# A change to a kernel

A Trainium2 kernel in raw Bass. Each change is traced through the code before it is run; then its result is given, and at the end why.

## The inputs

From the reference program:

~~~python
D_MODEL = 1024
BATCH = 1
SEQ = 256
DEPTH = 2
MLA_HEADS = 6
MLA_NOPE = 64
MLA_ROPE = 32
MLA_V = 64
MLA_Q_RANK = 256
MLA_KV_RANK = 128
ATTN_Q_BLOCK = 128
RET_HEADS = 5
RET_DK = 64
RET_DV = 64
RET_CHUNK = 128
MOBA_HEADS = 5
MOBA_DH = 64
MOBA_BLOCK = 256
MOBA_TOPK = 3
MOBA_Q_CHUNK = 64
ROPE_THETA = 10000.0
LN_EPS = 1e-5
RMS_EPS = 1e-6
D_FF = 2816
N_EXPERTS = 8
TOP_K = 2
D_FF_EXPERT = 3584
DN_ALPHA = (2 * DEPTH) ** 0.25
DN_BETA = (8 * DEPTH) ** -0.25
W_MLA_OUT = MLA_HEADS * MLA_V
W_RET_OUT = RET_HEADS * RET_DV
W_MOBA_OUT = MOBA_HEADS * MOBA_DH
MIX_WIDTH = W_MLA_OUT + W_RET_OUT + W_MOBA_OUT
IN_SIZES = (MLA_Q_RANK, MLA_KV_RANK, MLA_ROPE,
            RET_HEADS * RET_DK, RET_HEADS * RET_DK, RET_HEADS * RET_DV, RET_HEADS * RET_DV,
            MOBA_HEADS * MOBA_DH, MOBA_HEADS * MOBA_DH, MOBA_HEADS * MOBA_DH)
D_IN = sum(IN_SIZES)
N_DENSE = (DEPTH + 1) // 2
N_MOE = DEPTH // 2
DEPTH_2 = 1
N_MEM = 256
D_MIX = D_MODEL
D_SGU = D_MIX // 2
def setup_inputs(seed=0):
    out = dict(first_inputs(seed))
    for name, value in second_inputs(seed + 1).items():
        if name != "x":
            out[name + "_2"] = value
    return out
def setup_inputs(seed=0):
    import zlib
    import numpy as np
    out = dict(_drawn_inputs(seed))
    spreads = {}
    factors = {'q_norm_g': 8.0,
     'kv_norm_g': 4.52,
     'beta_mla': 5.297,
     'beta_moba': 7.538,
     'ffn1_norm_2': 6.266,
     'mix_norm_2': 3.067,
     'sgu_ln_g_2': 8.0,
     'sgu_ln_b_2': 8.0,
     'out_norm_a_2': 5.529,
     'out_norm_b_2': 5.196,
     'cross_norm_2': 8.0,
     'mem_norm_2': 8.0,
     'ffn2_norm_2': 8.0,
     'final_norm_2': 2.755}
    for name, (base, spread) in spreads.items():
        noise = np.random.default_rng([zlib.crc32(name.encode()), seed]).standard_normal(out[name].shape)
        drawn = base * np.exp(spread * noise) if base else spread * noise
        out[name] = __import__('jax').numpy.asarray(drawn.astype(out[name].dtype))
    for name, factor in factors.items():
        out[name] = (out[name] * factor).astype(out[name].dtype)
    return out
~~~

## The kernel

This version passes the check below. Parts that the changes do not touch are left out, as marked.

~~~python
from contextlib import ExitStack
from math import lcm
import numpy as np
import concourse.bass as bass
from concourse import mybir
ALU = mybir.AluOpType
ACT = mybir.ActivationFunctionType
F32 = mybir.dt.float32
F32R = mybir.dt.float32r
I32 = mybir.dt.int32
AX = mybir.AxisListType.X
P = 128
T = 2
S = T * P
D = 1024
KD = D // P
CW = 2048
RAW = 6
SPLIT = 3
LEAD = SPLIT - 1
# ... lines 21 to 27 left out
RMS_EPS = 1e-6
MLA_H, NOPE, ROPE = 6, 64, 32
QD = NOPE + ROPE
RET_H = MOBA_H = 5
HD = 64
DIL_H = 8
# ... lines 34 to 40 stand in the diff
U_E = D_FFE // FU
U_MOE = NE * U_E
ROUNDS_E = 3 * U_E // RAW
GATHER_AT = (6, 9)
NEG = -1e30
PAIRS = ((("ret", 0), ("ret", 1)), (("ret", 2), ("ret", 3)), (("ret", 4), ("moba", 0)),
         (("moba", 1), ("moba", 2)), (("moba", 3), ("moba", 4)))
PAIR_OF = {head: (p, s) for p, pair in enumerate(PAIRS) for s, head in enumerate(pair)}
WORK = (list(PAIRS[0]) + [("mla", n) for n in range(MLA_H)] + list(PAIRS[1]) + list(PAIRS[2]) + list(PAIRS[3])
        + list(PAIRS[4]))
UNITS, UNIT_OF = [], []
for _head in WORK:
    _unit = ("mla", _head[1]) if _head[0] == "mla" else ("pair", PAIR_OF[_head][0])
    if _unit not in UNITS:
        UNITS.append(_unit)
# ... lines 56 to 66 stand in the diff
               ("tril", P), ("tri8", 64), ("ident", P)]
CONST_AT, CONST_W = {}, 0
for _name, _w in CONST_PARTS:
    CONST_AT[_name] = (CONST_W, CONST_W + _w)
    CONST_W += _w
COLS = {}
# ... lines 73 to 75 left out
    COLS[_name] = _n
    _n += _w
NCOL = _n
PROJ = [CW] * 2
def ffn_widths(units):
    return [CW] * (3 * units)
STREAM = []
# ... lines 83 to 89 stand in the diff
AT, WIDTH = {}, []
for _name, _ws in STREAM:
    AT[_name] = len(WIDTH)
    WIDTH += _ws
NCHUNK = len(WIDTH)
STREAM_LENGTH = [(_name, len(_ws)) for _name, _ws in STREAM]
LAYERS = range(DEPTH)
def _by_layer(*parts, skip=()):
# ... lines 98 to 104 stand in the diff
    "xt": [("emb", 4)] + _by_layer(("lat", 2), ("mix", KD), ("ln1_", 4), ("ln2_", 4), skip=("ln2_1",))
# ... lines 106 to 115 stand in the diff
    "resid": [(n, 4) for n in ("o0", "f0", "o1", "f1", "f2", "out2", "xo", "f3")],
}
for _k in ("s", "pt", "od", "o"):
    RAISED[_k] = [("at0", len(WORK)), ("at1", len(WORK)), ("dil", DIL_H)]
for _k in ("tq", "qk"):
    RAISED[_k] = [("at0", len(UNITS)), ("at1", len(UNITS)), ("dil", DIL_H)]
# ... lines 122 to 128 stand in the diff
def before(stage, kind):
    total = 0
    for name, count in RAISED[kind]:
# ... lines 132 to 135 left out
class Chunk:
    def __init__(self, base, it=0):
        self.raw = base % RAW
        self.split = base % SPLIT
        self.width = WIDTH[base]
        self.base = base
        self.n = base + LB * it
        self.landed = 16 * (base // RAW + 1) + (16 * (LB // RAW)) * it
def in_chunk(l, c):
    return AT[f"in{l}"] + c if c < 4 else AT[f"inb{l}"] + c - 4
# ... lines 146 to 150 left out
def program(nc, stream, x_in, mem_in, pos_in, consts, route_in, cols_in, rows_in, ws_in, out):
    with ExitStack() as ctx:
# ... lines 153 to 155 left out
        def sem(name):
            if name not in sems:
                sems[name] = ctx.enter_context(nc.semaphore(name))
            return sems[name]
        def at(stage, kind, count):
            if stage == "f1" and kind in UNIT_KINDS:
                return sem(f"f1_{kind}"), count
            return sem(kind), count + before(stage, kind)
# ... lines 164 to 176 left out
        whi = sb("whi", [P, SPLIT, CW], F32R)
        wlo = sb("wlo", [P, SPLIT, CW], F32R)
        x = sb("resid", [P, T, D])
        r = sb("r", [P, T, D])
        xth = sb("xth", [P, KD, S], F32R)
        xtl = sb("xtl", [P, KD, S], F32R)
# ... lines 183 to 193 left out
        cols = sb("cols", [P, NCOL])
# ... lines 195 to 199 left out
        ss = sb("ss", [P, 4])
        sd = sb("sd", [P, 4])
        rstd = sb("rstd", [P, 4])
# ... lines 203 to 211 left out
        ps = [ctx.enter_context(nc.psum_tensor(f"ps{b}", [P, 512], F32)) for b in range(8)]
# ... lines 213 to 215 left out
        ident = const("ident")
# ... lines 217 to 226 left out
        gated = r[:, :, :].rearrange("p t n -> p (t n)").rearrange("p (e t s) -> p e t s", e=NE, t=T)
# ... lines 228 to 234 left out
        def pair_columns(p, part, slot=0, heads=2):
# ... lines 236 to 240 left out
        used = sem("used")
        def f32(ap):
            return ap.bitcast(F32)
        block = ctx.enter_context(nc.Block())
        @block.sync
        def _(sp):
# ... lines 247 to 265 left out
        def _(pool):
            pool.memset(eps[:, 0:1], LN_EPS).then_inc(sem("eps_set"), 1)
            pool.memset(eps[:, 1:2], RMS_EPS).then_inc(sem("eps_set"), 1)
# ... lines 269 to 277 left out
            pool.dma_start(ident, consts[:, CONST_AT["ident"][0]:CONST_AT["ident"][1]]).then_inc(sem("ident_in"), 16)
            pool.dma_start(cols[:, :], cols_in).then_inc(sem("cols_in"), 16)
            pool.wait_ge(*at("emb", "x", 1))
            pool.dma_start(cst[:, 0:CONST_AT["ident"][0]], consts[:, 0:CONST_AT["ident"][0]]).then_inc(sem("const_in"), 16)
            pool.dma_start(posi[:, :], pos_in).then_inc(sem("pos_in"), 16)
            chained = [0]
            def link(ins):
                chained[0] += 1
                ins.then_inc(sem("pool_chain"), 1)
                pool.wait_ge(sem("pool_chain"), chained[0])
            def inverse_root(ready, dst, means, eps_value):
                pool.wait_ge(*ready)
                for a, b, src, scale in means:
                    m = pool.tensor_scalar(var[:, a:b], src, scale, eps_value, ALU.mult, ALU.add)
                link(m)
                pool.tensor_tensor(dst, var[:, means[0][0]:means[-1][1]], half[:, 0:means[-1][1] - means[0][0]],
                                   ALU.pow).then_inc(sem("rs"), 1)
            pool.wait_ge(sem("half_set"), 1)
# ... lines 296 to 303 stand in the diff
                    pool.wait_ge(*at("mix1", "x", T))
                    pool.dma_start(route, route_in.rearrange("p (n s) -> p n s", n=4)).then_inc(sem("route_in"), 16)
            rows(10, 1, ("ln2_1", "x"), T)
            pool.wait_ge(*at("ln2_1", "x", T))
# ... lines 308 to 316 left out
        def _(pe):
            def mm3(o, ah, al, bh, bl, start, stop):
                pe.matmul(o, ah, bh, start=start, stop=False, skip_group_check=True)
                pe.matmul(o, ah, bl, start=False, stop=False, skip_group_check=True)
                return pe.matmul(o, al, bh, start=False, stop=stop, skip_group_check=True)
            def chunk(c):
                pe.wait_ge(lo_done, c.n + 1)
            def split_done(stage, k):
                pe.wait_ge(*at(stage, "xt", (k // 2 + 1) * dict(RAISED["xt"])[stage] // (KD // 2)))
            def transpose_x(stage, src, kn=KD, banks=(0, 1, 2, 3)):
                for t in range(T):
                    pe.wait_ge(*at(stage, "x", t + 1))
                    for k in range(kn):
                        m = pe.transpose(ps[banks[k // 2]][:, (k % 2) * S + t * P:(k % 2) * S + (t + 1) * P],
                                         src[:, t, k * P:(k + 1) * P], ident)
                        if t == T - 1 and (k % 2 == 1 or k == kn - 1):
                            m.then_inc(sem("tr"), 1)
            def project(name, stage, ah, al, groups, kn, bank, ready, free, turned_in_course=None):
                n = AT[name]
                for g, (width, chunks) in enumerate(groups):
# ... lines 337 to 339 left out
                    for j in range(chunks):
# ... lines 341 to 343 left out
                        wh = whi[:, c.split, 0:per * width].rearrange("p (k n) -> p k n", k=per)
                        wl = wlo[:, c.split, 0:per * width].rearrange("p (k n) -> p k n", k=per)
                        for t in range(T):
                            if j == 0:
                                free(g, t)
                            for k in range(per):
                                kk = j * per + k
# ... lines 351 to 356 left out
                                m.then_inc(sem("pj"), 1)
                        m.then_inc(used, 1)
            def project_t(name, stage, ready, free):
                for g in range(2):
                    for j in range(2):
                        c = Chunk(AT[name] + 2 * g + j)
                        chunk(c)
                        wh = whi[:, c.split, :].rearrange("p (k n) -> p k n", k=4)
                        wl = wlo[:, c.split, :].rearrange("p (k n) -> p k n", k=4)
                        for q in range(4):
# ... lines 367 to 370 left out
                            for k in range(4):
                                kk = 4 * j + k
# ... lines 373 to 377 left out
                                m.then_inc(sem("pj"), 1)
                        m.then_inc(used, 1)
            def ffn(name, units, ready=None):
                first_chunk = AT[name]
                def gate_up(a, b, ready=None):
                    for j, c in enumerate((a, b)):
                        chunk(c)
                        wh = whi[:, c.split, :].rearrange("p (k n) -> p k n", k=4)
# ... lines 386 to 558 left out
                    pe.matmul(o[:, HD:2 * HD], pt[:, 2 * P:3 * P], v[1], start=False, stop=True).then_inc(sem("od"), 1)
# ... lines 560 to 568 left out
            def mixer(l, xt_stage):
                st, hd = f"in{l}", f"at{l}"
# ... lines 571 to 578 left out
                def in_part(g, j, t):
                    c = Chunk(in_chunk(l, 2 * g + j))
                    width = IN_WIDTHS[g]
# ... lines 582 to 585 left out
                    wh = whi[:, c.split, 0:4 * width].rearrange("p (k n) -> p k n", k=4)
                    wl = wlo[:, c.split, 0:4 * width].rearrange("p (k n) -> p k n", k=4)
                    for k in range(4):
                        kk = 4 * j + k
# ... lines 590 to 595 left out
                        m.then_inc(sem("pj"), 1)
                    if t == 1:
                        m.then_inc(used, 1)
                def latent(stage, width, ks, bank, free):
# ... lines 600 to 602 left out
                    wh = whi[:, c.split, 0:c.width].rearrange("p (k n) -> p k n", k=kn)
                    wl = wlo[:, c.split, 0:c.width].rearrange("p (k n) -> p k n", k=kn)
# ... lines 605 to 613 left out
                    m.then_inc(used, 1)
                def free_uq(t, part):
                    if (t, part) == (0, 0):
                        pe.wait_ge(*at(st, "ev1", 1))
                    elif (t, part) == (1, 0):
                        pe.wait_ge(*at(st, "ev0", 2))
                    elif (t, part) == (1, 1):
                        pe.wait_ge(*at(st, "ev1", 2))
                def turn_qk(i):
# ... lines 623 to 628 left out
                    else:
                        pe.wait_ge(*at(hd, "qk", u))
                    if kind == "mla":
                        pe.wait_ge(sem(f"rope{l}"), 1)
# ... lines 633 to 640 stand in the diff
                            m = pe.transpose(ps[B_TQ][0:src.shape[-1], s * S + t * P:s * S + (t + 1) * P], src, ident)
                    m.then_inc(sem("tq"), 1)
                def scores(i):
# ... lines 644 to 648 left out
                    pe.wait_ge(*at(hd, "qk", u + 1))
                    if i == 0:
                        pe.wait_ge(sem(f"kv{l}"), 1)
                    elif SOFT[i - 1]:
                        pe.wait_ge(*at(hd, "mx", soft_before(i)))
                    else:
                        pe.wait_ge(*at(hd, "pt", i))
# ... lines 656 to 662 left out
                def turn_p(i):
                    pe.wait_ge(*at(hd, "p", soft_before(i + 1)))
                    pe.wait_ge(*at(hd, "pt", i))
# ... lines 666 to 668 left out
                def outputs(i):
                    kind, n = WORK[i]
                    pt = probt[:, i % 2, :]
                    pe.wait_ge(*at(hd, "pt", i + 1))
                    if i >= 2:
                        pe.wait_ge(*at(hd, "o", i - 1))
# ... lines 675 to 682 left out
                    pe.matmul(o[:, HD:2 * HD], pt[:, 2 * P:3 * P], v[1], start=False, stop=True).then_inc(sem("od"), 1)
                def step(i):
                    if i < len(WORK):
                        turn_qk(i)
                    if 0 <= i - 3 < len(WORK) and SOFT[i - 3]:
                        outputs(i - 3)
                    if 0 <= i - 2 < len(WORK) and not SOFT[i - 2]:
                        outputs(i - 2)
                    if 0 <= i - 2 < len(WORK) and SOFT[i - 2]:
# ... lines 692 to 727 stand in the diff
                    in_part(1, j, t)
                transpose_x(f"lat{l}", h, kn=3, banks=(0, 1))
                in_part(1, 1, 1)
                pe.wait_ge(*at(f"lat{l}", "xt", 1))
                latent(f"uq{l}", 288, (0, 2), lambda t, part: UQ_BANKS[2 * t + part], free_uq)
                pe.wait_ge(*at(f"lat{l}", "xt", 2))
                latent(f"ukv{l}", 384, (2, 3), lambda t, part: 2 * t + part, lambda t, part: None)
# ... lines 735 to 757 stand in the diff
            for l in range(DEPTH):
                mixer(l, xt_stage)
                transpose_x(f"ln1_{l}", x)
                if l == 1:
# ... lines 762 to 769 left out
                    m.then_inc(used, 1)
# ... lines 771 to 858 left out
        def _(act):
            cursor = [0]
            chained = [0]
            def link(ins):
                chained[0] += 1
                ins.then_inc(sem("act_chain"), 1)
                act.wait_ge(sem("act_chain"), chained[0])
# ... lines 866 to 870 left out
            def advance(upto):
                while cursor[0] <= min(upto, NCHUNK - 1):
                    hi(Chunk(cursor[0]))
                    cursor[0] += 1
# ... lines 875 to 880 left out
                                       ACT.Copy).then_inc(sem("xh"), 1)
# ... lines 882 to 884 left out
                                       scale=cols[:, gain + k:gain + k + 1]).then_inc(sem("xh"), 1)
# ... lines 886 to 902 left out
                act.activation(dst, ps[bank][:, 0:width], func).then_inc(sem("ev0"), 1)
# ... lines 904 to 988 left out
            def dilated_heads(last):
                for i in range(DIL_H + 1):
                    if i < DIL_H:
                        act.wait_ge(*at("dil", "tq", i + 1))
                        act.activation(qkt[0:HD, i % 2, :], ps[i % 2][0:HD, :], ACT.Copy).then_inc(sem("qk"), 1)
# ... lines 994 to 997 left out
                    if i == GATING_ROOTS_AT:
# ... lines 999 to 1002 left out
                        act.activation(sd[:, 0:2], ss[:, 0:2], ACT.Sqrt, bias=eps[:, 1:2], scale=1.0 / 512).then_inc(
                            sem("sd"), 1)
            def mixer(l):
# ... lines 1006 to 1049 stand in the diff
                    evac_in(0, t)
                act.wait_ge(*at(st, "ev0", 1))
                act.wait_ge(*at(st, "ev1", 1))
# ... lines 1053 to 1059 left out
                for t in range(T):
                    for part in range(2):
                        if (t, part) == (1, 1):
                            act.wait_ge(used, AT[f"uq{l}"] + 1)
                        else:
                            act.wait_ge(sem("uq_done"), 3 * l + 2 * t + part + 1)
                        act.activation(qc[:, t, 3 * part:3 * part + 3, :],
# ... lines 1067 to 1081 stand in the diff
            split_x("emb")
# ... lines 1083 to 1089 stand in the diff
                    advance(AT["router"] + LEAD)
                    act.wait_ge(sem("rt_max"), 1)
                    for t in range(T):
# ... lines 1093 to 1115 left out
            act.activation(rot[:, 5], rot[:, 2], ACT.Sin, scale=0.5).then_inc(sem("sines"), 1)
# ... lines 1117 to 1145 left out
                act.wait_ge(*tile_done("wk", j))
# ... lines 1147 to 1155 left out
                act.wait_ge(*tile_done("wq", j))
# ... lines 1157 to 1174 left out
        def _(dve):
            cursor = [0]
            chained = [0]
            def link(ins):
                chained[0] += 1
                ins.then_inc(sem("dve_chain"), 1)
                dve.wait_ge(sem("dve_chain"), chained[0])
# ... lines 1182 to 1185 left out
            def advance(upto):
                while cursor[0] <= min(upto, NCHUNK - 1):
                    lo(Chunk(cursor[0]))
                    cursor[0] += 1
# ... lines 1190 to 1194 left out
                                          f32(dsth[:, 2 * b:2 * b + 2, :]), ALU.subtract).then_inc(sem("xt"), 1)
# ... lines 1196 to 1203 left out
                            m.then_inc(sem("xt"), 1)
# ... lines 1205 to 1250 left out
                dve.tensor_copy(dst, ps[bank][:, 0:width]).then_inc(sem("ev1"), 1)
# ... lines 1252 to 1355 left out
            ov = r[:, :, O_RET:O_MOBA].rearrange("p t (h d) -> p t h d", d=HD)
# ... lines 1357 to 1367 left out
            def normed(stage, n, bank, col, count):
                dve.wait_ge(*at(stage, "od", n + 1))
                dve.wait_ge(*at(stage, "ri", count))
                dve.tensor_tensor(r[:, :, col:col + HD], ps[bank][:, 0:2 * HD].rearrange("p (t d) -> p t d", t=T),
                                  rinv[:, n, :].unsqueeze(2).to_broadcast([P, T, HD]), ALU.mult).then_inc(sem("o"), 1)
# ... lines 1373 to 1388 left out
                        dve.wait_ge(*at("mixa", "sd", 1))
                        scale_part(0, 0, 512)
            def mixer(l):
# ... lines 1392 to 1399 stand in the diff
                    cos, sin = (const(c).rearrange("p (t d) -> p t d", t=T).unsqueeze(2).to_broadcast([P, T, n, 32])
                                for c in ("cos_b", "sin_b"))
                    x1, x2 = v[:, :, :, 0:32], v[:, :, :, 32:64]
# ... lines 1403 to 1408 left out
                    dve.tensor_tensor(x2, x2, tc, ALU.add).then_inc(sem(f"turned{l}"), 1)
                def rotate_queries():
# ... lines 1411 to 1417 left out
                    dve.sem_inc(sem(f"rope{l}"), 1)
                def retention_sums():
                    link(dve.tensor_reduce(ret_gs[:, 0], ov, AX, ALU.add))
                    link(dve.tensor_scalar(gs[:, 0, 0:10], gs[:, 0, 0:10], 1.0 / HD, None, ALU.mult))
                    sq = h[:, :, C_PAIR:C_PAIR + 320].rearrange("p t (h d) -> p t h d", d=HD)
                    for t in range(T):
                        m = dve.tensor_tensor(ov[:, t], ov[:, t], ret_gs[:, 0, t].unsqueeze(2).to_broadcast([P, RET_H, HD]),
                                              ALU.subtract)
# ... lines 1426 to 1459 stand in the diff
                    if kind == "ret":
                        dve.wait_ge(*at(hd, "od", i + 1))
# ... lines 1462 to 1465 left out
                def weigh(i):
                    kind, n = WORK[i]
                    dve.wait_ge(*at(hd, "s", i + 1))
# ... lines 1469 to 1476 left out
                def step(i):
                    if 0 <= i - 3 < len(WORK) and SOFT[i - 3]:
                        dve.reciprocal(rinv[:, i - 3, :], rsum[:, i - 3, :]).then_inc(sem("ri"), 1)
                        take_outputs(i - 3)
                    if 0 <= i - 2 < len(WORK) and not SOFT[i - 2]:
                        take_outputs(i - 2)
                    if 0 <= i - 2 < len(WORK) and SOFT[i - 2]:
                        n = i - 2
                        dve.wait_ge(*at(hd, "tp", soft_before(n + 1)))
# ... lines 1486 to 1508 stand in the diff
                dve.wait_ge(*at(f"lat{l}", "rs", 1))
                for t in range(T):
# ... lines 1511 to 1518 left out
                dve.wait_ge(used, AT[f"ukv{l}"] + 1)
                for t in range(T):
                    for part in range(2):
                        kv = ps[2 * t + part][:, 0:384].rearrange("p (h d) -> p h d", h=3)
# ... lines 1523 to 1539 stand in the diff
            dve.wait_ge(sem("cols_in"), 16)
# ... lines 1541 to 1548 stand in the diff
                    advance(AT["router"] + LEAD)
                    dve.wait_ge(used, AT["router"] + 1)
# ... lines 1551 to 1742 left out
    parts["mla"] = tiles(causal) * f(QD ** 0.5)
    slopes = f(2.0) ** (f(-8.0) * (np.arange(MOBA_H, dtype=f) + 1) / f(MOBA_H))
    parts["moba"] = np.stack([tiles(np.where(j <= i, -s * (i - j).astype(f), NEG)) for s in slopes], axis=1) * f(HD ** 0.5)
# ... lines 1746 to 1761 left out
    return np.concatenate([q.astype(np.float32) for q in parts], axis=1)
def lay_out_stream(a):
    big = np.zeros((NCHUNK, P, CW), np.float32)
    def project(name, w):
        n = AT[name]
        for c in range(0, w.shape[1], 512):
            part = w[:, c:c + 512]
# ... lines 1769 to 1777 left out
    def ffn(name, gate, up, down):
# ... lines 1779 to 1781 left out
        for u in range(units):
# ... lines 1783 to 1785 left out
            first = first_chunk + max(3 * u - 1, 0)
# ... lines 1787 to 1789 left out
            big[last] = down[e, c:c + FU].reshape(2, P, D).transpose(1, 0, 2).reshape(P, CW)
    first = np.cumsum([0, 256, 128, 32] + [320] * 7)
# ... lines 1792 to 1803 stand in the diff
        for g, wide in enumerate(IN_WIDTHS):
            v = w[:, c:c + wide].reshape(KD, P, wide).transpose(1, 0, 2)
            c += wide
            for j in range(2):
# ... lines 1808 to 1815 stand in the diff
    ffn("f2", a["ffn1_w_gate_2"], a["ffn1_w_up_2"], a["ffn1_w_down_2"])
    project("in2", a["w_in_2"][0])
# ... lines 1818 to 1855 left out
~~~

## The check

Each version is built for the chip and then run in the instruction-level simulator with its race detector on. The run must end, and the outputs must be finite and agree with the reference within bounds. A version can fail by a data race, a semaphore race, a deadlock, NaN or inf, wrong values, a read of memory that it has not written, or a refusal by the build. The simulator fills memory that was never written with NaN and refuses most reads of bytes that still belong to an earlier tile. The race detector takes semaphore waits and drains, with what follows from them, as order. Queue order serves between TensorE's matmuls and transposes, except in the row-tile case below; on another engine it does not order a compute instruction's write after an earlier compute instruction's read, whatever the distance. It also counts as data races, when nothing orders them, two engines on one PSUM bank and 32-partition quadrant, reads included; two matmuls from different row tiles of one tiling mode into one bank and quadrant; and two Pool instructions in which different Q7 cores both read or both write the same 16 partitions, the cores being counted from each operand's start partition. A wait on an engine's compute instruction covers its earlier compute instructions. Most reads of SBUF or PSUM bytes last written under another tensor's name are refused, padding included.

## Change 1, to the kernel above

~~~diff
--- before.py
+++ after.py
@@ -34,7 +34,7 @@
 X_H, X_D = 4, 256
 D_IN = 2656
 D_IN2 = 2560
-C_ROPE, C_RG, C_PAIR, W_PAIR = 384, 416, 480, 448
+C_ROPE, C_PAIR, W_PAIR, C_RG = 384, 416, 384, 2336
 O_RET, O_MOBA = 384, 704
 D_FF, D_FFE, NE = 2816, 3584, 8
 U_FF = D_FF // FU
@@ -56,11 +56,13 @@
     UNIT_OF.append(UNITS.index(_unit))
 SOFT = [_kind != "ret" for _kind, _ in WORK]
 IN_GROUPS = 6
-IN_WIDTHS = [C_PAIR, W_PAIR, W_PAIR, W_PAIR, W_PAIR, W_PAIR - HD]
-STEPS_BY_GROUP = {2: {3: [0], 4: [1]}, 3: {1: [2], 2: [3], 3: [4], 4: [5]}, 4: {1: [6], 2: [7], 3: [8], 4: [9]},
-                  5: {1: [10], 2: [11], 3: [12], 4: [13]}}
-ROTATE_AT = {2: 1, 6: 2}
-GATES_AT, MLA_SQUARES_AT, RET_SUMS_AT, SCALE_AT = 10, 12, 13, 14
+IN_WIDTHS = [C_PAIR, 512, 512, 512, 384, RET_H * HD]
+PAIR_GROUP = (1, 2, 3, 3, 4)
+STEPS_BY_GROUP = {2: {2: 0, 3: 1, 4: 2}, 3: {1: 3, 2: 4, 3: 5, 4: 6}, 4: {1: 7, 2: 8, 3: 9, 4: 10},
+                  5: {1: 11, 2: 12, 3: 13, 4: 14}}
+ROTATE_AT = {3: 1, 7: 2}
+MLA_SQUARES_AT, SUMS_AT, GATES_AT, NORM_AT = 11, 12, 15, 16
+MIX_TURNS = ((0, 2, 4), (2, 3, 5), (3, 5, 0), (5, 7, 1), (7, 8, 2))
 B_TQ, B_S, B_TP, B_O = 7, 0, 1, 2
 CONST_PARTS = [("ret", RET_H * S), ("moba", MOBA_H * 384), ("mla", 384), ("dil", 384), ("cos_a", T * 16),
                ("sin_a", T * 16), ("cos_b", T * 32), ("sin_b", T * 32), ("inv_freq", 8),
@@ -83,7 +85,7 @@
 for _l in range(DEPTH):
     _in = [KD // 2 * _w for _w in IN_WIDTHS for _ in range(2)]
     STREAM += [(f"in{_l}", _in[0:4]), (f"uq{_l}", [2 * 576]), (f"ukv{_l}", [768]), (f"inb{_l}", _in[4:]),
-               (f"o{_l}", PROJ * 2)]
+               (f"o{_l}", [3 * 512] * 2 + [CW] * 2 + [1024])]
     STREAM += [("f0", ffn_widths(U_FF))] if _l == 0 else [("router", [KD * NE]), ("f1", ffn_widths(U_MOE))]
 STREAM += [("f2", ffn_widths(U_FF)), ("in2", PROJ * 5), ("out2", PROJ * 2), ("wk", PROJ * 2), ("wv", PROJ * 2),
            ("wq", PROJ * 2), ("xo", PROJ * 2), ("f3", ffn_widths(U_FF))]
@@ -98,7 +100,7 @@
     return [(f"{n}{l}", c) for l in LAYERS for n, c in parts if f"{n}{l}" not in skip]
 _ffns = [("f0", U_FF), ("f2", U_FF), ("f3", U_FF)]
 RAISED = {
-    "tr": [("emb", 4)] + _by_layer(("lat", 2), ("mix", 4), ("ln1_", 4), ("ln2_", 4), skip=("ln2_1",))
+    "tr": [("emb", 4)] + _by_layer(("lat", 2), ("mix", 5), ("ln1_", 4), ("ln2_", 4), skip=("ln2_1",))
     + [(n, 4) for n in ("n1", "nmix", "mix2", "nmem", "ncross", "xo", "n2")],
     "xh": [("emb", 4)] + _by_layer(("lat", 3), ("mix", KD), ("ln1_", 4), ("ln2_", 4), skip=("ln2_1",))
     + [(n, 4 if n == "xo" else KD) for n in ("n1", "nmix", "mix2", "nmem", "ncross", "xo", "n2")],
@@ -106,10 +108,10 @@
     + [(n, 4 if n == "xo" else KD) for n in ("n1", "nmix", "mix2", "nmem", "ncross", "xo", "n2")],
     "sd": [("emb", T)] + _by_layer(("ln1_", T), ("ln2_", T))
     + [(n, 1 if n in ("sgu", "mixa", "mix2") else T) for n in ("n1", "nmix", "sgu", "mixa", "mix2", "nmem", "ncross", "n2", "fin")],
-    "x": [("emb", T)] + _by_layer(("lat", T), ("mix", 2 * T), ("ln1_", T), ("ln2_", T))
+    "x": [("emb", T)] + _by_layer(("lat", T), ("mix", 5), ("ln1_", T), ("ln2_", T))
     + [(n, T) for n in ("n1", "nmix", "mix2", "nmem", "ncross", "xo", "n2")],
     "mv": [("emb", 1)] + _by_layer(("ln1_", 1), ("ln2_", 1)),
-    "pj": _by_layer(("in", 6), ("o", 2)) + [("in2", 5), ("out2", 2), ("wk", 6), ("wv", 2), ("wq", 6), ("xo", 2)],
+    "pj": _by_layer(("in", 6), ("o", 3)) + [("in2", 5), ("out2", 2), ("wk", 6), ("wv", 2), ("wq", 6), ("xo", 2)],
     "ev0": _by_layer(("in", 6)) + [("in2", 7), ("wv", 2)],
     "ev1": _by_layer(("in", 6)) + [("in2", 3), ("wv", 2)],
     "ev": _by_layer(("uq", 4)) + [("wk", KD), ("wq", KD)],
@@ -122,7 +124,7 @@
 for _k in ("mx", "p", "tp", "ri"):
     RAISED[_k] = [("at0", sum(SOFT)), ("at1", sum(SOFT)), ("dil", DIL_H)]
 RAISED["sq"] = _by_layer(("lat", 1), ("mla", 1), ("moba", 1))
-RAISED["rs"] = _by_layer(("lat", 1), ("ret", 1), ("mla", 1), ("moba", 1))
+RAISED["rs"] = _by_layer(("lat", 1), ("mla", 1), ("ret", 1), ("moba", 1))
 UNIT_KINDS = ("sg", "hu", "ut", "hh", "ht")
 for _k, _c in (("sg", T), ("hu", T), ("ut", 1), ("hh", 1), ("ht", 1)):
     RAISED[_k] = [(n, _c * u) for n, u in _ffns]
@@ -296,8 +298,8 @@
             for l in range(DEPTH):
                 rows(2 + 4 * l, 2, ("emb" if l == 0 else "ln2_0", "x"), T)
                 inverse_root(at(f"lat{l}", "sq", 1), rstd[:, :], ((0, 2, ss[:, 0:2], 1.0 / 256), (2, 4, ss[:, 2:4], 1.0 / 128)), RMS_EPS)
+                inverse_root(at(f"mla{l}", "sq", 1), rstd[:, 0:2], ((0, 2, ss[:, 0:2], 1.0 / 384),), RMS_EPS)
                 inverse_root((sem(f"ret{l}_var"), 1), gs[:, 3, 0:10], ((4, 14, gs[:, 1, 0:10], 4.0 / HD),), 4.0 * RMS_EPS)
-                inverse_root(at(f"mla{l}", "sq", 1), rstd[:, 0:2], ((0, 2, ss[:, 0:2], 1.0 / 384),), RMS_EPS)
                 inverse_root(at(f"moba{l}", "sq", 1), rstd[:, 2:4], ((2, 4, ss[:, 2:4], 1.0 / 320),), RMS_EPS)
                 rows(4 + 4 * l, 2, (f"ln1_{l}", "x"), T)
                 if l == 1:
@@ -633,8 +635,8 @@
                     elif n <= 2:
                         pe.wait_ge(sem(f"turned{l}"), n + 1)
                     else:
-                        pe.wait_ge(*at(st, "ev0", n + 2))
-                        pe.wait_ge(*at(st, "ev1", n + 2))
+                        pe.wait_ge(*at(st, "ev0", PAIR_GROUP[n] + 1))
+                        pe.wait_ge(*at(st, "ev1", PAIR_GROUP[n] + 1))
                     for s in range(2):
                         for t in range(T):
                             src = (qc, kc)[s][:, t, n, :] if kind == "mla" else h[:, t, pair_columns(n, s)]
@@ -692,36 +694,35 @@
                         turn_p(i - 2)
                     if 0 <= i - 1 < len(WORK):
                         scores(i - 1)
-                def turn_mix(part, banks):
-                    for t in range(T):
-                        pe.wait_ge(*at(f"mix{l}", "x", T * part + t + 1))
-                        if part == 0 and t == 0:
-                            pe.wait_ge(*at(st, "ev0", IN_GROUPS))
-                            pe.wait_ge(*at(hd, "qk", len(UNITS)))
-                        for k in range(4):
-                            kk = 4 * part + k
-                            m = pe.transpose(ps[banks[k // 2]][:, (k % 2) * S + t * P:(k % 2) * S + (t + 1) * P],
-                                             r[:, t, kk * P:(kk + 1) * P], ident)
-                            if t == T - 1 and k % 2 == 1:
-                                m.then_inc(sem("tr"), 1)
-                def o_part(j, n, t, ks=range(4)):
-                    c = Chunk(AT[f"o{l}"] + 2 * j + n)
-                    if t == 0 and ks[0] == 0:
+                def turn_mix(part):
+                    a, b, bank = MIX_TURNS[part]
+                    for t in range(T):
+                        pe.wait_ge(*at(f"mix{l}", "x", {0: t + 1, 1: t + 1, 2: 3}.get(part, 4 + t)))
+                        if t == 0 and part < 2:
+                            pe.wait_ge(*at(st, ("ev1", "ev0")[part], (5, 6)[part]))
+                        for k in range(a, b):
+                            m = pe.transpose(ps[bank][:, (k - a) * S + t * P:(k - a) * S + (t + 1) * P],
+                                             r[:, t, k * P:(k + 1) * P], ident)
+                    m.then_inc(sem("tr"), 1)
+                def o_part(c, t, n, ks, col, width):
+                    wh = whi[:, c.split, 0:width * len(ks)].rearrange("p (k n) -> p k n", k=len(ks))
+                    wl = wlo[:, c.split, 0:width * len(ks)].rearrange("p (k n) -> p k n", k=len(ks))
+                    for j, kk in enumerate(ks):
+                        pe.wait_ge(*at(f"mix{l}", "xt", next(b for a, b, _ in MIX_TURNS if kk < b)))
+                        m = mm3(ps[4 + 2 * t + n][:, :], xth[:, kk, t * P:(t + 1) * P], xtl[:, kk, t * P:(t + 1) * P],
+                                wh[:, j, col:col + 512], wl[:, j, col:col + 512], start=(kk == 0), stop=(kk == KD - 1))
+                    return m
+                def o_latent(n, t):
+                    c = Chunk(AT[f"o{l}"] + n)
+                    if t == 0:
                         chunk(c)
-                    if j == 0 and n == 0 and ks[0] == 0:
-                        pe.wait_ge(*at(st, "ev1", (5, 6)[t]))
-                    wh = whi[:, c.split, :].rearrange("p (k n) -> p k n", k=4)
-                    wl = wlo[:, c.split, :].rearrange("p (k n) -> p k n", k=4)
-                    for k in ks:
-                        kk = 4 * j + k
-                        split_done(f"mix{l}", kk)
-                        m = mm3(ps[4 + 2 * t + n][:, :], xth[:, kk, t * P:(t + 1) * P], xtl[:, kk, t * P:(t + 1) * P],
-                                wh[:, k, :], wl[:, k, :], start=(kk == 0), stop=(kk == KD - 1))
-                    if ks[-1] == 3:
-                        if t == 1:
-                            m.then_inc(used, 1)
-                        elif j == 1:
-                            m.then_inc(sem("pj"), 1)
+                    if (n, t) == (0, 1):
+                        pe.wait_ge(*at(st, "ev1", 6))
+                    if (n, t) == (1, 1):
+                        pe.wait_ge(*at(hd, "qk", len(UNITS)))
+                    m = o_part(c, t, n, range(0, 3), 0, 512)
+                    if t == 1:
+                        m.then_inc(used, 1)
                 for j, t in ((0, 0), (0, 1), (1, 0), (1, 1)):
                     in_part(0, j, t)
                 for j, t in ((0, 0), (0, 1), (1, 0)):
@@ -735,23 +736,38 @@
                 for g in range(2, IN_GROUPS):
                     for n, (j, t) in enumerate(((0, 0), (0, 1), (1, 0), (1, 1))):
                         in_part(g, j, t)
-                        for i in STEPS_BY_GROUP[g].get(n + 1, ()):
-                            step(i)
-                step(14)
+                        if n + 1 in STEPS_BY_GROUP[g]:
+                            step(STEPS_BY_GROUP[g][n + 1])
+                        if g == IN_GROUPS - 1 and n >= 2:
+                            turn_mix(n - 2)
                 step(15)
-                turn_mix(0, (5, 7))
-                o_part(0, 0, 0)
+                o_latent(0, 0)
                 step(16)
-                o_part(0, 0, 1)
+                o_latent(0, 1)
                 step(17)
-                o_part(0, 1, 0, range(0, 2))
+                o_latent(1, 0)
+                turn_mix(2)
                 step(18)
-                o_part(0, 1, 0, range(2, 4))
-                o_part(0, 1, 1)
-                turn_mix(1, (0, 1))
-                for n in range(2):
-                    for t in range(T):
-                        o_part(1, n, t)
+                o_latent(1, 1)
+                first = AT[f"o{l}"] + 2
+                b, c, d = (Chunk(first + n) for n in range(3))
+                chunk(b)
+                for t in range(T):
+                    for n in range(2):
+                        m = o_part(b, t, n, range(3, 5), 512 * n, 1024)
+                m.then_inc(used, 1)
+                for part in (3, 4):
+                    turn_mix(part)
+                for t in range(T):
+                    chunk(c)
+                    for n in range(2):
+                        m = o_part(c, t, n, range(5, 7), 512 * n, 1024)
+                    if t == T - 1:
+                        m.then_inc(used, 1)
+                    chunk(d)
+                    for n in range(2):
+                        m = o_part(d, t, n, range(7, 8), 512 * n, 1024)
+                        m.then_inc(used if (t, n) == (1, 1) else sem("pj"), 1)
             pe.wait_ge(sem("ident_in"), 16)
             transpose_x("emb", x)
             xt_stage = "emb"
@@ -1006,44 +1022,40 @@
                 st, hd = f"in{l}", f"at{l}"
                 def evac_in(g, t):
                     act.wait_ge(*group_done(st, g, t))
-                    a = C_PAIR + W_PAIR * (g - 1) if g else 0
+                    a = sum(IN_WIDTHS[:g])
                     act.activation(h[:, t, a:a + IN_WIDTHS[g]], ps[in_bank(g, t)][:, 0:IN_WIDTHS[g]], ACT.Copy).then_inc(
                         sem(f"ev{t}"), 1)
                 def squares(stage, parts):
                     for src, junk, dst in parts:
                         m = act.activation(junk, src, ACT.Square, accum_out=dst)
                     m.then_inc(sem("sq"), 1)
-                def split_mix(part, banks):
-                    for k in range(4):
-                        kk = 4 * part + k
-                        if k % 2 == 0:
-                            act.wait_ge(*at(f"mix{l}", "tr", 2 * part + k // 2 + 1))
-                        act.activation(xth[:, kk, :], ps[banks[k // 2]][:, (k % 2) * S:(k % 2 + 1) * S], ACT.Copy,
-                                       scale=cols[:, COLS[f"mix{l}"] + kk:COLS[f"mix{l}"] + kk + 1]).then_inc(sem("xh"), 1)
+                def split_mix(part):
+                    a, b, bank = MIX_TURNS[part]
+                    act.wait_ge(*at(f"mix{l}", "tr", part + 1))
+                    for k in range(a, b):
+                        act.activation(xth[:, k, :], ps[bank][:, (k - a) * S:(k - a + 1) * S], ACT.Copy,
+                                       scale=cols[:, COLS[f"mix{l}"] + k:COLS[f"mix{l}"] + k + 1]).then_inc(sem("xh"), 1)
                 def step(i):
-                    g = 2 + i // 4
-                    if g < IN_GROUPS and i % 4 < 2:
-                        evac_in(g, i % 4)
+                    g = 2 + (i - 1) // 4
+                    if 1 <= i < 15 and i % 4 in (1, 2):
+                        evac_in(g, i % 4 - 1)
                     if i < len(WORK) and (i == 0 or UNIT_OF[i - 1] != UNIT_OF[i]):
                         u = UNIT_OF[i]
                         d = QD if UNITS[u][0] == "mla" else P
                         act.wait_ge(*at(hd, "tq", u + 1))
                         act.activation(qkt[0:d, u % 2, :], ps[B_TQ][0:d, :], ACT.Copy).then_inc(sem("qk"), 1)
-                    if i % 2 == 0:
-                        advance(in_chunk(l, 7 + i // 2) if i <= 8 else AT[f"o{l}"] + min((i - 10) // 2, 2))
+                    if i % 2 == 1 and i < 16:
+                        advance(in_chunk(l, 7 + i // 2) if i <= 9 else AT[f"o{l}"] + (i - 11) // 2)
                     if 0 <= i - 1 < len(WORK) and SOFT[i - 1]:
                         softmax(hd, i - 1, soft_before(i))
                     if i == GATES_AT:
-                        act.wait_ge(*at(st, "ev0", 5))
-                        act.wait_ge(*at(st, "ev1", 5))
-                        gates = h[:, :, C_RG:C_RG + RET_H * W_PAIR].rearrange("p t (g n) -> p t g n", n=W_PAIR)
-                        for t in range(T):
-                            m = act.activation(h[:, t, 0:RET_H * HD].rearrange("p (g n) -> p g n", n=HD),
-                                               gates[:, t, :, 0:HD], ACT.Tanh, scale=0.5)
-                        m.then_inc(sem(f"gate{l}"), 1)
+                        act.wait_ge(*at(st, "ev0", IN_GROUPS))
+                        act.wait_ge(*at(st, "ev1", IN_GROUPS))
+                        act.activation(h[:, :, 0:RET_H * HD], h[:, :, C_RG:C_RG + RET_H * HD], ACT.Tanh,
+                                       scale=0.5).then_inc(sem(f"gate{l}"), 1)
                     if i == MLA_SQUARES_AT:
                         act.wait_ge(*at(hd, "o", WORK.index(("mla", MLA_H - 1)) + 1))
-                        act.wait_ge(sem(f"gated{l}"), 1)
+                        act.wait_ge(sem(f"turned{l}"), 3)
                         squares(f"mla{l}", [(r[:, t, 0:384], h[:, t, 0:384], ss[:, t:t + 1]) for t in range(T)])
                 advance(in_chunk(l, 3))
                 for t in range(T):
@@ -1067,15 +1079,17 @@
                                        ps[UQ_BANKS[2 * t + part]][:, 0:288].rearrange("p (h d) -> p h d", h=3),
                                        ACT.Copy).then_inc(sem("ev"), 1)
                 advance(in_chunk(l, 6))
-                for i in range(16):
+                for i in range(17):
                     step(i)
-                split_mix(0, (5, 7))
-                for i in range(16, 17):
-                    step(i)
+                    if i in (13, 14):
+                        split_mix(i - 13)
                 advance(AT[f"o{l}"] + 3)
+                split_mix(2)
                 act.wait_ge(*at(hd, "o", len(WORK)))
-                squares(f"moba{l}", [(r[:, t, O_MOBA:D], h[:, t, 0:320], ss[:, 2 + t:3 + t]) for t in range(T)])
-                split_mix(1, (0, 1))
+                squares(f"moba{l}", [(r[:, t, O_MOBA:D], h[:, t, C_PAIR:C_PAIR + 320], ss[:, 2 + t:3 + t]) for t in range(T)])
+                advance(AT[f"o{l}"] + 4)
+                split_mix(3)
+                split_mix(4)
             act.wait_ge(sem("eps_set"), 2)
             ln_roots("emb", (sem("x_in1"), 16))
             advance(LEAD - 1)
@@ -1083,7 +1097,7 @@
             act.wait_ge(sem("cols_in"), 16)
             for l in range(DEPTH):
                 mixer(l)
-                advance(AT[f"o{l}"] + 3 + LEAD)
+                advance(AT[f"o{l}"] + 4 + LEAD)
                 ln_roots(f"ln1_{l}", at(f"o{l}", "resid", 4))
                 split_x(f"ln1_{l}")
                 if l == 1:
@@ -1392,8 +1406,8 @@
                 st, hd = f"in{l}", f"at{l}"
                 def rotate_pair(p):
                     heads = 1 if p == 2 else 2
-                    dve.wait_ge(*at(st, "ev0", p + 2))
-                    dve.wait_ge(*at(st, "ev1", p + 2))
+                    dve.wait_ge(*at(st, "ev0", PAIR_GROUP[p] + 1))
+                    dve.wait_ge(*at(st, "ev1", PAIR_GROUP[p] + 1))
                     a = C_PAIR + W_PAIR * p
                     v = h[:, :, a:a + 4 * HD].rearrange("p t (h d) -> p t h d", d=HD)[:, :, ::3 - heads, :]
                     n = 2 * heads
@@ -1426,34 +1440,30 @@
                     link(m)
                     link(dve.tensor_tensor(sq, ov, ov, ALU.mult))
                     dve.tensor_reduce(ret_gs[:, 1], sq, AX, ALU.add).then_inc(sem(f"ret{l}_var"), 1)
-                gates = h[:, :, C_RG:C_RG + RET_H * W_PAIR].rearrange("p t (g n) -> p t g n", n=W_PAIR)[:, :, :, 0:HD]
+                gates = h[:, :, C_RG:C_RG + RET_H * HD]
                 def retention_gates():
                     dve.wait_ge(sem(f"gate{l}"), 1)
-                    for t in range(T):
-                        m = dve.scalar_tensor_tensor(out=gates[:, t], in0=h[:, t, 0:RET_H * HD].rearrange("p (g n) -> p g n", n=HD),
-                                                     scalar=1.0, in1=gates[:, t], op0=ALU.add, op1=ALU.mult)
-                    link(m)
-                    dve.sem_inc(sem(f"gated{l}"), 1)
+                    link(dve.scalar_tensor_tensor(out=gates, in0=h[:, :, 0:RET_H * HD], scalar=1.0, in1=gates, op0=ALU.add,
+                                                  op1=ALU.mult))
                 def retention_norm():
                     dve.wait_ge(*at(f"ret{l}", "rs", 1))
                     for t in range(T):
                         m = dve.tensor_tensor(ov[:, t], ov[:, t], ret_gs[:, 3, t].unsqueeze(2).to_broadcast([P, RET_H, HD]),
                                               ALU.mult)
                     link(m)
-                    dve.tensor_tensor(ov, ov, gates, ALU.mult)
+                    dve.tensor_tensor(r[:, :, O_RET:O_MOBA], r[:, :, O_RET:O_MOBA], gates, ALU.mult).then_inc(sem("x"), 1)
                 def scale(stage, n, a, b):
                     dve.wait_ge(*at(stage, "rs", 1))
                     for t in range(T):
                         dve.tensor_scalar(r[:, t, a:b], r[:, t, a:b], rstd[:, n + t:n + t + 1], None, ALU.mult).then_inc(
                             sem("x"), 1)
-                def split_mix(part, banks):
-                    for k in range(4):
-                        kk = 4 * part + k
-                        if k % 2 == 0:
-                            dve.wait_ge(*at(f"mix{l}", "xh", kk + 2))
-                        dve.scalar_tensor_tensor(out=xtl[:, kk, :], in0=ps[banks[k // 2]][:, (k % 2) * S:(k % 2 + 1) * S],
-                                                 scalar=cols[:, COLS[f"mix{l}"] + kk:COLS[f"mix{l}"] + kk + 1],
-                                                 in1=f32(xth[:, kk, :]), op0=ALU.mult, op1=ALU.subtract).then_inc(sem("xt"), 1)
+                def split_mix(part):
+                    a, b, bank = MIX_TURNS[part]
+                    dve.wait_ge(*at(f"mix{l}", "xh", b))
+                    for k in range(a, b):
+                        dve.scalar_tensor_tensor(out=xtl[:, k, :], in0=ps[bank][:, (k - a) * S:(k - a + 1) * S],
+                                                 scalar=cols[:, COLS[f"mix{l}"] + k:COLS[f"mix{l}"] + k + 1],
+                                                 in1=f32(xth[:, k, :]), op0=ALU.mult, op1=ALU.subtract).then_inc(sem("xt"), 1)
                 def take_outputs(i):
                     kind, n = WORK[i]
                     col = {"ret": O_RET, "moba": O_MOBA, "mla": 0}[kind] + HD * n
@@ -1486,23 +1496,23 @@
                         dve.tensor_copy(probt[:, n % 2, 0:3 * P], ps[B_TP][:, 0:3 * P]).then_inc(sem("pt"), 1)
                     if 0 <= i - 1 < len(WORK):
                         weigh(i - 1)
-                    if i % 2 == 0:
-                        advance(in_chunk(l, 7 + i // 2) if i <= 8 else AT[f"o{l}"] + min((i - 10) // 2, 2))
+                    if i % 2 == 1 and i < 16:
+                        advance(in_chunk(l, 7 + i // 2) if i <= 9 else AT[f"o{l}"] + (i - 11) // 2)
                     if i == 17:
                         advance(AT[f"o{l}"] + 3)
                     if i in ROTATE_AT:
                         rotate_pair(ROTATE_AT[i])
-                    if i == GATES_AT:
+                    if i == SUMS_AT:
+                        dve.wait_ge(*at(hd, "o", WORK.index(("ret", RET_H - 1)) + 1))
+                        retention_sums()
+                        scale(f"mla{l}", 0, 0, 384)
+                    if i == NORM_AT:
                         retention_gates()
-                    if i == RET_SUMS_AT:
-                        retention_sums()
-                    if i == SCALE_AT:
                         retention_norm()
-                        scale(f"mla{l}", 0, 0, 384)
                 advance(in_chunk(l, 3))
                 dve.wait_ge(*at(st, "ev0", 1))
                 dve.wait_ge(*at(st, "ev1", 1))
-                v = h[:, :, C_ROPE:C_RG]
+                v = h[:, :, C_ROPE:C_PAIR]
                 tmp = [small[:, 2 * a:2 * a + 2, :] for a in range(4)]
                 cos, sin = (const(c).rearrange("p (t d) -> p t d", t=T) for c in ("cos_a", "sin_a"))
                 rotate(v[:, :, 0:16], v[:, :, 16:32], cos, sin, tmp)
@@ -1523,17 +1533,20 @@
                         dve.tensor_copy(kc[:, t, 3 * part:3 * part + 3, 0:NOPE], kv[:, :, 0:NOPE])
                         dve.tensor_copy(vc[:, t, 3 * part:3 * part + 3, :], kv[:, :, NOPE:])
                     link(dve.tensor_copy(kc[:, t, :, NOPE:QD],
-                                         h[:, t, C_ROPE:C_RG].unsqueeze(1).to_broadcast([P, MLA_H, ROPE])))
+                                         h[:, t, C_ROPE:C_PAIR].unsqueeze(1).to_broadcast([P, MLA_H, ROPE])))
                 dve.sem_inc(sem(f"kv{l}"), 1)
                 rotate_queries()
                 advance(in_chunk(l, 6))
-                for i in range(16):
+                for i in range(19):
                     step(i)
-                split_mix(0, (5, 7))
-                for i in range(16, 19):
-                    step(i)
+                    if i in (13, 14):
+                        split_mix(i - 13)
+                    if i == 17:
+                        split_mix(2)
                 scale(f"moba{l}", 2, O_MOBA, D)
-                split_mix(1, (0, 1))
+                advance(AT[f"o{l}"] + 4)
+                split_mix(3)
+                split_mix(4)
             layer_norm("emb", 0, lambda t: dve.wait_ge(sem(f"x_in{t}"), 16))
             split_x("emb")
             advance(LEAD - 1)
@@ -1541,8 +1554,8 @@
             dve.wait_ge(sem("const_in"), 16)
             for l in range(DEPTH):
                 mixer(l)
-                advance(AT[f"o{l}"] + 3 + LEAD)
-                dve.wait_ge(used, AT[f"o{l}"] + 4)
+                advance(AT[f"o{l}"] + 4 + LEAD)
+                dve.wait_ge(used, AT[f"o{l}"] + 5)
                 layer_norm(f"ln1_{l}", 2 + 4 * l, lambda t: sums(f"o{l}", r, ALPHA, 1.0, t))
                 split_x(f"ln1_{l}")
                 if l == 1:
@@ -1792,12 +1805,10 @@
     parts = dict(zip(("ret q", "ret k", "ret v", "gate", "moba q", "moba k", "moba v"), first[3:]))
     def head_columns(part, n):
         return np.arange(parts[part] + HD * n, parts[part] + HD * (n + 1))
-    order = [np.arange(416), head_columns("gate", 0)]
-    for p, pair in enumerate(PAIRS):
+    order = [np.arange(C_PAIR)]
+    for pair in PAIRS:
         order += [head_columns(f"{kind} {part}", n) for part in "qkv" for kind, n in pair]
-        if p < RET_H - 1:
-            order.append(head_columns("gate", p + 1))
-    order = np.concatenate(order)
+    order = np.concatenate(order + [head_columns("gate", n) for n in range(RET_H)])
     for l in range(DEPTH):
         w = a["w_in"][l][:, order]
         c = 0
@@ -1808,8 +1819,13 @@
                 big[in_chunk(l, 2 * g + j), :, 0:4 * wide] = v[:, 4 * j:4 * j + 4].reshape(P, 4 * wide)
         big[AT[f"uq{l}"], :, 0:1152] = a["w_uq"][l].reshape(2, P, 576).transpose(1, 0, 2).reshape(P, 1152)
         big[AT[f"ukv{l}"], :, 0:768] = a["w_ukv"][l]
-        v = a["w_o"][l].reshape(2, 4, P, 2, 512).transpose(0, 3, 2, 1, 4)
-        big[AT[f"o{l}"]:AT[f"o{l}"] + 4] = v.reshape(4, P, CW)
+        v = a["w_o"][l].reshape(KD, P, D).transpose(1, 0, 2)
+        n = AT[f"o{l}"]
+        for part in range(2):
+            big[n + part, :, 0:1536] = v[:, 0:3, 512 * part:512 * part + 512].reshape(P, 1536)
+        big[n + 2] = v[:, 3:5].reshape(P, CW)
+        big[n + 3] = v[:, 5:7].reshape(P, CW)
+        big[n + 4, :, 0:1024] = v[:, 7]
     ffn("f0", a["ffn_w_gate"], a["ffn_w_up"], a["ffn_w_down"])
     big[AT["router"], :, 0:KD * NE] = a["router"][0].reshape(KD, P, NE).transpose(1, 0, 2).reshape(P, KD * NE)
     ffn("f1", a["exp_w_gate"][0], a["exp_w_up"][0], a["exp_w_down"][0])
~~~

### Trace

**1. Inventory, in diff order.**
- Columns of `h`: C_PAIR 416, W_PAIR 384, C_RG 2336. The gates become one block.
- IN_WIDTHS, PAIR_GROUP, step tables and MIX_TURNS (banks 4, 5, 0, 1, 2).
- Stream: `o{l}` goes from 4 to 5 chunks.
- RAISED: `tr` mix 5, `x` mix 5, `pj` o 3; `rs` order mla, ret, moba.
- Pool: the mla root moves before the ret root.
- PE: `turn_qk` waits; `turn_mix`, `o_part`, `o_latent`; schedule.
- ACT: evacuation steps, gates, squares, `split_mix`, advances; `gated` gives way to `turned` >= 3.
- DVE: rotation waits, gates, norm, sums, `split_mix`, advances.
- Host: column order and `w_o` layout.

**2. Widths and layout.** 416+512+512+512+384+320 = 2656 = D_IN. Group ends are 416, 928, 1440, 1952, 2336, 2656. Pairs start at 416, 800, 1184, 1568, 1952, and their last columns lie in groups 1, 2, 3, 3, 4, which is PAIR_GROUP. The host order is 416 columns, then q, k, v of two heads per pair, then five gates: the same map. For `w_o`, chunks 0 and 1 hold k 0..2 by 512 columns (1536), chunks 2 and 3 hold k 3,4 and 5,6 by 1024 (2048), and chunk 4 holds k 7 (1024). `o_part` views them with width 512 and `col` 0, or width 1024 and `col` 512*n. These agree.

**3. Work order.** WORK is ret0, ret1, mla0..5, ret2, ret3, ret4, moba0..4 (16 items, 11 units). Non-soft items are taken at step i+2, soft ones at i+3. At DVE step 12 item 10 (ret4) is taken, so `o` is 11 and the new wait for ret4 is met by DVE's own earlier increments. ACT step 11 asks for `o` 8, raised at DVE step 10.

**4. Chunk splits.** Both engines advance at odd steps: 1→7, 3→8, 5→9, 7→10, 9→11, then 11, 13, 15→o+0, o+1, o+2. With three slots, chunk 7 needs chunk 4 used (group 2 n=1, before PE step 0). Chunk 9 needs 6 (before PE step 4), and 11 needs 8 (before PE step 8). o+2 needs in-chunk 11, used at group 5 n=3 before PE step 14. o+3 needs o+0, used by `o_latent(0, 1)` after PE step 16, which needs nothing from DVE step 17. o+4 needs o+1, used by `o_latent(1, 1)`; DVE asks for it only after its moba scale. No cycle here.

**5. Evacuations.** g = 2+(i-1)//4 gives steps 1,2→g2, 5,6→g3, 9,10→g4, 13,14→g5. Step 13 waits for group 5 t=0, finished by PE n=2 before PE step 13. Rotations at DVE steps 3 and 7 need `ev` 3 and 4, from ACT steps 2 and 6. Pair 4 at PE step 14 needs 5, from ACT step 10. `in_bank` is left out.

**6. Could early mix splitting overwrite `xth` while group 5 is still projecting?** `turn_mix(0)` follows n=2, and `in_part(5, 1, 1)` follows it. That part reads kk = 4*j+k = 4..7. ACT's `split_mix(0)` writes `xth` k 0,1, and DVE the same rows of `xtl`. Parts with j=0 precede the transposes that raise `tr`. The rows are disjoint, and k 2 and 3,4 come after all of group 5.

**7. Banks of the turns.** Part 0 in bank 4 waits `ev1` 5 and part 1 in bank 5 waits `ev0` 6. The old code guarded its reuse of bank 4 with `ev1` 5 and bank 5 with `ev0` 6, so these are the matching evacuations. `o_latent` guards bank 6 by `ev1` 6 and bank 7 by `qk` 11. Banks 4 and 5 are free once `xt` 2 and 3 are reached; the `xt` wait precedes each start matmul, and DVE's split itself waited `xh` b, so both readers are done. Within a split, ACT and DVE never read one bank together, because `at(mix,"xh",b)` covers every ACT read of that part.

**8. Late banks 0, 1, 2.** Is `turn_mix(2)` in bank 0 safe with no bank wait? It waits `x` 3, raised in DVE step 16 after `weigh(15)`, the last reader of scores. The wait `mx` before each new score that follows a soft item shows that softmax does not hold that bank. Banks 1 and 2 wait `x` 4, raised after DVE step 18, which follows the last `probt` copy and last output. Closed.

**9. Counts of `x`, `tr`, `pj`.** `x`: mla 2, norm 1, moba 2 = 5. Part 2 reads r columns 384..639, complete at 3; part 3 begins at 640, spanning both sources, and waits 4 and 5. `tr` is one per part = 5. `xt` thresholds 2, 3, 5, 7, 8 match the slices. `pj` comes from (0,0), (0,1), (1,0) = 3, and (1,1) raises `used`. The later `used` wait of AT+5 covers all four banks.

**10. Waiting round the new splits.** ACT and DVE pause after step 13 for PE's `turn_mix(0)`. PE step 13 needs `p` of item 11 (ACT 12), `mx` of item 11 (DVE 12) and unit 9's `qk` (ACT 12), none behind the pause. After step 14, PE needs `ev0` 6, given in ACT step 13. `split_mix(2)` on DVE, between steps 17 and 18, waits for ACT, which waits for PE before its step 18. PE got there with DVE step 16's `x` 3 and ACT step 16's `p`. No cycle.

**11. Pool reorder.** The mla root now writes var[0:2] without the ret `link` between it and the lat `pow` that read var[0:4]. Is that write ordered? Pool waits mla `sq`; ACT raised it after `o` 8, and DVE raised that after waiting lat `rs`, which the `pow` signals. Ordered by the chain. DVE waits for mla `rs` after raising `ret_var`, while Pool's mla root needs only `sq`. RAISED has the same order as Pool.

**12. Scratch in `h`.** ACT squares write columns 0..383 at step 11, and Tanh rewrites 0..319 at step 15. ACT has by then waited `tr` 1, which follows DVE's scale and so mla `sq`. DVE reads the Tanh result after `gate{l}`. The sums' scratch and moba junk at 416..735 lie in pair 0, whose PE reads ended by `od` 2. The moba squares wait `o` 16, after DVE's reduce of that scratch. In-place retention writes at step 16 follow the link after `sq`'s product.

**13. Remaining.** Pool's `mix1` `x` T wait is now met earlier, but Pool has already waited for moba `sq`, later than DVE step 18. AT["f1"] moves from 70 to 72. `Chunk` derives slots from `base`; the loop lines of the loader are left out, and no printed line needs a particular remainder.

**14. Weighing.** No fault was found. The riskiest new access is the write of `xth[:, 0:2]` while the last projection part runs, closed by `kk = 4 * j + k` with j=1. Next is bank 0 reuse, closed by `x` 3 following `weigh(15)`. The rest of the doubt lies in unprinted lines such as `in_bank` and the loader. The version is expected to pass.

Verdict before the run: it passes the check (chance of passing: 85 in 100).

### Result

The version passed the check. It also gave the right result on a Trainium2 chip.

## Why change 1 passed

A near version failed with a data race:

~~~text
RaceCondition: Single-core race (core 0)
READ(r) without proper synchronization with prior op WRITE(r) which is DVE instruction #138, but this READ is only synchronized with DVE instructions through #136.
Prior Instruction I-10230 : DVE TensorCopy wait:S[od]>=11 out=[dt.float32@r_set+640:[[2048, 128], [1024, 2], [1, 64]]] in=[dt.float32@ps2_set:[[512, 128], [1, 128]]]  update:S[o]++1
Current Instruction I-10234 : DVE TensorReduce out=[dt.float32@gs_set:[[64, 128], [1, 10]]] in=[dt.float32@r_set+384:[[2048, 128], [1024, 2], [64, 5], [1, 64]]] op=AluOpType.add axis=AxisListType.X  update:S[dve_chain]++1
~~~

From that version to this one:

~~~diff
--- before.py
+++ after.py
@@ -1504,4 +1504,5 @@
                         rotate_pair(ROTATE_AT[i])
                     if i == SUMS_AT:
+                        dve.wait_ge(*at(hd, "o", WORK.index(("ret", RET_H - 1)) + 1))
                         retention_sums()
                         scale(f"mla{l}", 0, 0, 384)
~~~

The easiest place to break was DVE step 12. There `take_outputs(10)` writes ret4's 64 columns of `r`, and in the same step `retention_sums()` reduces all five retention heads. The message of the near version names this pair. I-10230 waits `S[od]>=11`, writes at `r_set+640` and raises `S[o]`. I-10234 reads `r_set+384` over 5 by 64 elements, columns 384..703, so 640..703 overlap. The read was ordered only through DVE #136, and the write is #138.

The one differing line, `dve.wait_ge(*at(hd, "o", WORK.index(("ret", RET_H - 1)) + 1))`, waits for count 11 in that stage, the very increment of that write.

The rule comes from the message and from the Trainium skill's VectorE page: the DRAIN does not make a same-engine read after write safe, and a semaphore does.

In the kernel before the change the sums ran at step 13. `weigh(12)` came first with its wait for `s` 13. PE's `scores(12)` had waited `mx` for item 11, which DVE likely raises in `weigh(11)`, after the write (the raising line is left out). At step 12 the wait in `weigh(11)` reaches back only to `pt` 11, likely raised in step 11, before the write. The near version on the chip: not run.

The trace in hindsight. The forecast was right. Step 3 met the deciding line: "the new wait for ret4 is met by DVE's own earlier increments", with item 10 taken at step 12 and `o` at 11, both correct on recount. It tested that wait only for deadlock. It never said that the wait orders ret4's write before the reduce, and step 14 ranked `xth` and bank 0 as the risks instead. Steps 7 and 13 leaned on left-out lines, `in_bank` and the loader. The pass settles both in the simulator, and the chip run gave the right result there too.

To carry over. When a VectorE read is moved to an earlier step of a software pipeline, find which semaphore wait then lies between it and the last VectorE write of the same columns. A wait that looks already satisfied by the engine's own increments may be the only line that orders the two.
